# Regrouping the attention heads across score, softmax and value stages, with one more Vector-engine wait in the gated mix

A Trainium2 kernel in raw Bass, reviewed for correctness before it was run.

## The reference

~~~python
import jax
import jax.numpy as jnp
from jax import lax
import numpy as np
D_MODEL = 1024
BATCH = 1
SEQ = 256
DEPTH = 1
EPS = 1e-6
ROPE_THETA = 10000.0
Q_BLOCK = 128
A_HEADS = 8
A_HEAD_DIM = 64
A_WIDTH = A_HEADS * A_HEAD_DIM
MOBA_BLOCK = 256
MOBA_TOPK = 3
B_HEADS = 8
B_NOPE = 64
B_ROPE = 32
B_QK = B_NOPE + B_ROPE
B_V = 64
B_Q_RANK = 384
B_KV_RANK = 256
B_WIDTH = B_HEADS * B_V
D_FF = 4 * D_MODEL
IN_SPLITS = (A_WIDTH, A_WIDTH, A_WIDTH, B_Q_RANK, B_KV_RANK, B_ROPE, D_MODEL, D_MODEL)
IN_WIDTH = sum(IN_SPLITS)
kernel_name = "hybrid_gated_moba_mla_block"
def rmsnorm(x, g):
    xf = x.astype(jnp.float32)
    y = xf * lax.rsqrt(jnp.mean(xf * xf, axis=-1, keepdims=True) + EPS)
    return (y * g.astype(jnp.float32)).astype(x.dtype)
def rope(x, pos):
    half = x.shape[-1] // 2
    inv_freq = jnp.power(ROPE_THETA, -jnp.arange(half, dtype=jnp.float32) / half)
    ang = pos.astype(jnp.float32)[:, None] * inv_freq[None, :]
    cos = jnp.cos(ang)[None, :, None, :]
    sin = jnp.sin(ang)[None, :, None, :]
    xf = x.astype(jnp.float32)
    x1, x2 = xf[..., :half], xf[..., half:]
    return jnp.concatenate([x1 * cos - x2 * sin, x2 * cos + x1 * sin], axis=-1).astype(x.dtype)
def moba_attention(q, k, v):
    b, h, s, dh = q.shape
    nb = -(-s // MOBA_BLOCK)
    pad = nb * MOBA_BLOCK - s
    padw = ((0, 0), (0, 0), (0, pad), (0, 0))
    kb = jnp.pad(k, padw).reshape(b, h, nb, MOBA_BLOCK, dh)
    vb = jnp.pad(v, padw).reshape(b, h, nb, MOBA_BLOCK, dh)
    k_mean = jnp.mean(kb.astype(jnp.float32), axis=3)
    topk = min(MOBA_TOPK, nb)
    scale = dh ** -0.5
    bi = jnp.arange(b)[:, None, None, None]
    hi = jnp.arange(h)[None, :, None, None]
    blk_ids = jnp.arange(nb)
    in_blk = jnp.arange(MOBA_BLOCK)
    def one_chunk(c):
        start = c * Q_BLOCK
        qc = lax.dynamic_slice_in_dim(q, start, Q_BLOCK, axis=2)
        qpos = start + jnp.arange(Q_BLOCK)
        qblk = start // MOBA_BLOCK
        gate = jnp.einsum('bhtd,bhnd->bhtn', qc.astype(jnp.float32), k_mean)
        gate = jnp.where(blk_ids < qblk, gate, -jnp.inf)
        _, sel = lax.top_k(gate, topk)
        valid = sel < qblk
        k_sel = kb[bi, hi, sel]
        v_sel = vb[bi, hi, sel]
        k_own = lax.dynamic_index_in_dim(kb, qblk, axis=2, keepdims=False)
        v_own = lax.dynamic_index_in_dim(vb, qblk, axis=2, keepdims=False)
        own_mask = (qblk * MOBA_BLOCK + in_blk)[None, :] <= qpos[:, None]
        s_sel = jnp.einsum('bhtd,bhtkld->bhtkl', qc, k_sel,
                           preferred_element_type=jnp.float32) * scale
        s_sel = jnp.where(valid[..., None], s_sel, -jnp.inf)
        s_own = jnp.einsum('bhtd,bhld->bhtl', qc, k_own,
                           preferred_element_type=jnp.float32) * scale
        s_own = jnp.where(own_mask, s_own, -jnp.inf)
        scores = jnp.concatenate(
            [s_sel.reshape(b, h, Q_BLOCK, topk * MOBA_BLOCK), s_own], axis=-1)
        p = jax.nn.softmax(scores, axis=-1).astype(v.dtype)
        p_sel = p[..., :topk * MOBA_BLOCK].reshape(b, h, Q_BLOCK, topk, MOBA_BLOCK)
        p_own = p[..., topk * MOBA_BLOCK:]
        return (jnp.einsum('bhtkl,bhtkld->bhtd', p_sel, v_sel)
                + jnp.einsum('bhtl,bhld->bhtd', p_own, v_own))
    out = lax.map(one_chunk, jnp.arange(s // Q_BLOCK))
    return jnp.moveaxis(out, 0, 2).reshape(b, h, s, dh)
def mla_attention(q_nope, q_rope, k_nope, k_rope, v):
    b, h, s, _ = q_nope.shape
    scale = B_QK ** -0.5
    kpos = jnp.arange(s)
    def one_chunk(c):
        start = c * Q_BLOCK
        qn = lax.dynamic_slice_in_dim(q_nope, start, Q_BLOCK, axis=2)
        qr = lax.dynamic_slice_in_dim(q_rope, start, Q_BLOCK, axis=2)
        qpos = start + jnp.arange(Q_BLOCK)
        sc = (jnp.einsum('bhtd,bhsd->bhts', qn, k_nope, preferred_element_type=jnp.float32)
              + jnp.einsum('bhtd,bsd->bhts', qr, k_rope, preferred_element_type=jnp.float32)) * scale
        sc = jnp.where(kpos[None, :] <= qpos[:, None], sc, -jnp.inf)
        p = jax.nn.softmax(sc, axis=-1).astype(v.dtype)
        return jnp.einsum('bhts,bhsd->bhtd', p, v)
    out = lax.map(one_chunk, jnp.arange(s // Q_BLOCK))
    return jnp.moveaxis(out, 0, 2).reshape(b, h, s, v.shape[-1])
def setup_inputs(seed: int = 0) -> dict:
    key = jax.random.key(seed)
    ks = jax.random.split(key, 15)
    def dense(k, fan_in, shape):
        return jax.random.normal(k, shape, jnp.float32) * fan_in ** -0.5
    def gain(k, shape):
        return 1.0 + 0.02 * jax.random.normal(k, shape, jnp.float32)
    return {
        "x": jax.random.normal(ks[0], (BATCH, SEQ, D_MODEL), jnp.float32),
        "g_mix": gain(ks[1], (DEPTH, D_MODEL)),
        "w_in": dense(ks[2], D_MODEL, (DEPTH, D_MODEL, IN_WIDTH)),
        "b_gate": 0.02 * jax.random.normal(ks[3], (DEPTH, 2, D_MODEL), jnp.float32),
        "g_cq": gain(ks[4], (DEPTH, B_Q_RANK)),
        "w_q_up": dense(ks[5], B_Q_RANK, (DEPTH, B_Q_RANK, B_HEADS * B_QK)),
        "g_ckv": gain(ks[6], (DEPTH, B_KV_RANK)),
        "w_kv_up": dense(ks[7], B_KV_RANK, (DEPTH, B_KV_RANK, B_HEADS * (B_NOPE + B_V))),
        "w_o_a": dense(ks[8], A_WIDTH, (DEPTH, A_WIDTH, D_MODEL)),
        "w_o_b": dense(ks[9], B_WIDTH, (DEPTH, B_WIDTH, D_MODEL)),
        "w_out": dense(ks[10], D_MODEL, (DEPTH, D_MODEL, D_MODEL)),
        "g_mlp": gain(ks[11], (DEPTH, D_MODEL)),
        "w_ff1": dense(ks[12], D_MODEL, (DEPTH, D_MODEL, D_FF)),
        "w_ff2": dense(ks[13], D_FF, (DEPTH, D_FF, D_MODEL)),
        "g_final": gain(ks[14], (D_MODEL,)),
    }
def reference(x, g_mix, w_in, b_gate, g_cq, w_q_up, g_ckv, w_kv_up, w_o_a, w_o_b,
              w_out, g_mlp, w_ff1, w_ff2, g_final):
    b, s, _ = x.shape
    pos = jnp.arange(s)
    offsets = [int(o) for o in np.cumsum(IN_SPLITS)[:-1]]
    for l in range(DEPTH):
        h = rmsnorm(x, g_mix[l])
        proj = jnp.einsum('bsd,de->bse', h, w_in[l])
        qa, ka, va, cq, ckv, kr, gate_a, gate_b = jnp.split(proj, offsets, axis=-1)
        qa = rope(qa.reshape(b, s, A_HEADS, A_HEAD_DIM), pos).transpose(0, 2, 1, 3)
        ka = rope(ka.reshape(b, s, A_HEADS, A_HEAD_DIM), pos).transpose(0, 2, 1, 3)
        va = va.reshape(b, s, A_HEADS, A_HEAD_DIM).transpose(0, 2, 1, 3)
        o_a = moba_attention(qa, ka, va).transpose(0, 2, 1, 3).reshape(b, s, A_WIDTH)
        qb = jnp.einsum('bsr,re->bse', rmsnorm(cq, g_cq[l]), w_q_up[l]).reshape(b, s, B_HEADS, B_QK)
        q_nope = qb[..., :B_NOPE].transpose(0, 2, 1, 3)
        q_rope = rope(qb[..., B_NOPE:], pos).transpose(0, 2, 1, 3)
        kv = jnp.einsum('bsr,re->bse', rmsnorm(ckv, g_ckv[l]), w_kv_up[l]).reshape(
            b, s, B_HEADS, B_NOPE + B_V)
        k_nope = kv[..., :B_NOPE].transpose(0, 2, 1, 3)
        v_b = kv[..., B_NOPE:].transpose(0, 2, 1, 3)
        k_rope = rope(kr[:, :, None, :], pos)[:, :, 0, :]
        o_b = mla_attention(q_nope, q_rope, k_nope, k_rope, v_b).transpose(0, 2, 1, 3).reshape(
            b, s, B_WIDTH)
        y_a = jnp.einsum('bse,ed->bsd', o_a, w_o_a[l])
        y_b = jnp.einsum('bse,ed->bsd', o_b, w_o_b[l])
        g_a = jax.nn.sigmoid(gate_a + b_gate[l, 0])
        g_b = jax.nn.sigmoid(gate_b + b_gate[l, 1])
        x = x + jnp.einsum('bsd,de->bse', g_a * y_a + g_b * y_b, w_out[l])
        h2 = rmsnorm(x, g_mlp[l])
        u = jax.nn.relu(jnp.einsum('bsd,df->bsf', h2, w_ff1[l]))
        x = x + jnp.einsum('bsf,fd->bsd', u * u, w_ff2[l])
    return rmsnorm(x, g_final)
_drawn_inputs = setup_inputs
def setup_inputs(seed=0):
    import zlib
    import numpy as np
    out = dict(_drawn_inputs(seed))
    spreads = {}
    factors = {'g_mix': 8.0, 'b_gate': 8.0, 'g_cq': 8.0, 'g_ckv': 8.0, 'g_mlp': 9.054, 'g_final': 8.278}
    for name, (base, spread) in spreads.items():
        noise = np.random.default_rng([zlib.crc32(name.encode()), seed]).standard_normal(out[name].shape)
        drawn = base * np.exp(spread * noise) if base else spread * noise
        out[name] = jnp.asarray(drawn.astype(out[name].dtype))
    for name, factor in factors.items():
        out[name] = (out[name] * factor).astype(out[name].dtype)
    return out
~~~

## The kernel before

This version failed with a data race:

~~~text
PsumBankConflict: PSUM bank conflict (core 0): PE WRITE(ps) and the earlier PE WRITE(ps) both use PSUM bank 4, partitions 0-31, and nothing orders them: the earlier instruction is PE instruction #399 and engine PE is only synchronized with PE instructions through #372. PSUM collision: two Tensor Engine matmuls from different row tiles (stationary operands at SBUF partitions 0 and 64, tiling mode 64x128) write the same PSUM bank quadrant (partitions 0-127 and 0-127) without ordering. The PE array runs different row tiles of one tiling mode concurrently; on trn2 this is NRT error 1004 (PSUM_COLLISION) at 4 or more fp32 columns per matmul and silently wrong sums at 1-2 columns. Order the two with a semaphore wait, or put them on different banks. (neuron-cc's scheduler fences such pairs, in a pass concourse does not run; Tile serializes the accesses to each PSUM bank.)
Prior Instruction I-1623 :  PE Matmult wait:S[qkT_ready]>=10 out=[dt.float32@ps_set+2048:[[4096, 128], [1, 128]]] in=[dt.float32@qkT_a_set+1024:[[2048, 64], [1, 128]], dt.float32@qkT_a_set:[[2048, 64], [1, 128]]] start_tensor_calc=True stop_tensor_calc=False tile_size=(64, 128) tile_position=(0, 0) 
Current Instruction I-1625 :  PE Matmult out=[dt.float32@ps_set+2176:[[4096, 128], [1, 128]]] in=[dt.float32@qkT_a_set+132096:[[2048, 64], [1, 128]], dt.float32@qkT_a_set+131072:[[2048, 64], [1, 128]]] start_tensor_calc=True stop_tensor_calc=False tile_size=(64, 128) tile_position=(64, 0) 
~~~

Parts that the change does not touch are left out, as marked.

~~~python
from contextlib import ExitStack
import numpy as np
import concourse.bass as bass
from concourse import mybir
F32 = mybir.dt.float32
F32R = mybir.dt.float32r
BF16 = mybir.dt.bfloat16
ALU = mybir.AluOpType
ACT = mybir.ActivationFunctionType
AX_X = mybir.AxisListType.X
P = 128
SEQ, D = 256, 1024
TT = SEQ // P
KT = D // P
A_HEADS, A_DIM = 8, 64
A_WIDTH = A_HEADS * A_DIM
B_HEADS, B_NOPE, B_ROPE, B_V = 8, 64, 32, 64
B_QK = B_NOPE + B_ROPE
Q_RANK, KV_RANK = 384, 256
D_FF = 4 * D
EPS = 1e-6
ROPE_THETA = 10000.0
SCALE_A = float(A_DIM) ** -0.5
SCALE_B = float(B_QK) ** -0.5
MASKED = -3.0e38
HALF = 512
COL_QA, COL_KA, COL_VA = 0, A_WIDTH, 2 * A_WIDTH
COL_CQ = 3 * A_WIDTH
COL_CKV = COL_CQ + Q_RANK
CKV_W = KV_RANK + B_ROPE
COL_GATE = COL_CKV + CKV_W
CQ, CKV, KA, QA, VA, QB0, QB1, KVB0, KVB1, GATE0 = range(10)
NGATE = 2 * D // HALF
CHUNKS = GATE0 + NGATE
SHAPE = {CQ: (Q_RANK, KT), CKV: (CKV_W, KT), KA: (HALF, KT), QA: (HALF, KT), VA: (HALF, KT),
         QB0: (4 * B_QK, 3), QB1: (4 * B_QK, 3), KVB0: (HALF, 2), KVB1: (HALF, 2)}
SHAPE.update({GATE0 + n: (HALF, KT) for n in range(NGATE)})
SLOTS = 4
SLOT_W = 2048
UNITS_OF = {}
_u = 0
for _c in range(CHUNKS):
    _n = 2 if SHAPE[_c][1] == KT else 1
    UNITS_OF[_c] = (_u, _n, SHAPE[_c][1] // _n)
    _u += _n
U_GATE = UNITS_OF[GATE0][0]
U_WO = _u
U_OUT = U_WO + 4
U_FF = U_OUT + 4
FF_CHUNKS = D_FF // HALF
UNITS = U_FF + 4 * FF_CHUNKS
AHEAD = SLOTS - 1
GROUPS = [(path, t, h, 4 >> t) for path in range(2) for t in range(TT) for h in range(0, 8, 4 >> t)]
NG = len(GROUPS)
G_SLOT = 1
STEPS = 4 * NGATE
O_GROUP = [max(g for g in range(NG) if GROUPS[g][:2] == (path, t)) for path in range(2) for t in range(TT)]
O_STEP = [g + G_SLOT + 3 for g in O_GROUP]
QK_BANK = (7, 4, 5, 6)
Y_BANK = (2, 0, 2, 0)
ROW_BANK = (2, 3, 0, 1)
def rope_tables(dim):
    half = dim // 2
    inv = np.power(np.float32(ROPE_THETA), -np.arange(half, dtype=np.float32) / np.float32(half))
    ang = np.arange(SEQ, dtype=np.float32)[:, None] * inv.astype(np.float32)[None, :]
    cos, sin = np.cos(ang).astype(np.float32), np.sin(ang).astype(np.float32)
    c = np.concatenate([cos, cos], axis=1).reshape(TT, P, dim).transpose(1, 0, 2)
    s = np.concatenate([-sin, sin], axis=1).reshape(TT, P, dim).transpose(1, 0, 2)
    return np.ascontiguousarray(np.stack([c, s], axis=1))
def hybrid_block(nc, x, g_mix, w_in, b_gate, g_cq, w_q_up, g_ckv, w_kv_up, w_o_a, w_o_b, w_out,
                 g_mlp, w_ff1, w_ff2, g_final, rope_a, rope_b, out):
    x_v = x[0].rearrange("(t p) d -> p t d", p=P)
    out_v = out[0].rearrange("(t p) d -> p t d", p=P)
    w_in_v = w_in[0].rearrange("(k p) n -> p k n", p=P)
    w_q_v = w_q_up[0].rearrange("(k p) n -> p k n", p=P)
    w_kv_v = w_kv_up[0].rearrange("(k p) n -> p k n", p=P)
    w_o_v = [w_o_a[0].rearrange("(k p) n -> p k n", p=P), w_o_b[0].rearrange("(k p) n -> p k n", p=P)]
    w_out_v = w_out[0].rearrange("(k p) n -> p k n", p=P)
    w1_v = w_ff1[0].rearrange("(k p) n -> p k n", p=P)
    with ExitStack() as ctx:
        def sb(name, shape, dt):
            return ctx.enter_context(nc.sbuf_tensor(name, shape, dt))
        def sem(name):
            return ctx.enter_context(nc.semaphore(name))
        raw = sb("raw", [P, SLOTS, SLOT_W], F32)
        whi = sb("whi", [P, SLOTS, SLOT_W], F32R)
        wlo = sb("wlo", [P, SLOTS, SLOT_W], F32R)
        xs = sb("xs", [P, TT, D], F32)
        xT_hi = sb("xT_hi", [P, KT, SEQ], F32R)
        xT_lo = sb("xT_lo", [P, KT, SEQ], F32R)
        lat_hi = sb("lat_hi", [P, 8, SEQ], F32R)
        lat_lo = sb("lat_lo", [P, 8, SEQ], F32R)
        gates = sb("gates", [P, TT, 2 * D], F32)
        v_a = sb("v_a", [P, TT, A_WIDTH], F32)
        v_b = sb("v_b", [P, TT, B_HEADS * B_V], F32)
# ... lines 96 to 110 left out
        rstd = sb("rstd", [P, 16], F32)
        negmax = sb("negmax", [P, NG, 4], F32)
        rowsum = sb("rowsum", [P, 4, 8], F32)
        rrow = sb("rrow", [P, 4, 8], F32)
        ps = ctx.enter_context(nc.psum_tensor("ps", [P, 8, HALF], F32))
        N_MIX, N_CQ, N_CKV, N_MLP, N_FIN = 0, 2, 4, 6, 8
        R_QA, R_QB = 10, 12
        SSQ_MLP, SSQ_FIN = 6, 10
# ... lines 119 to 121 left out
        g_fin_row = qkT_b[:, 1, 4:8, :].rearrange("p a b -> p (a b)")
        oT_hi = lat_hi[:, :, :].rearrange("p (path k) s -> p path k s", path=2)
        oT_lo = lat_lo[:, :, :].rearrange("p (path k) s -> p path k s", path=2)
        final_rows = qkT_b[:, 0, :, :].rearrange("p (t a) b -> p t (a b)", t=TT)
        x_landed = [sem(f"x_landed{t}") for t in range(TT)]
# ... lines 127 to 170 left out
        m_part = sem("m_part")
        m_rows = sem("m_rows")
        m_turned = sem("m_turned")
        mT_hi = sem("mT_hi")
# ... lines 175 to 189 left out
        ACT_READ = {CQ: (lat_rows, 2), CKV: (lat_rows, 4), VA: (act_read, 2), QB0: (rows_act, 2),
                    QB1: (rows_act, 4), KVB0: (rows_act, 6), KVB1: (rows_act, 8)}
        DVE_READ = {CKV: (krope_done, 2), KA: (rows_dve, 2), QA: (rows_dve, 4), QB0: (rows_dve, 6),
# ... lines 193 to 206 left out
        def unit_source(u):
# ... lines 208 to 218 left out
            if u < U_OUT:
                n, path = divmod(u - U_WO, 2)
                return w_o_v[path][:, :, n * HALF:(n + 1) * HALF]
            n, k = divmod(u - U_OUT, 2)
            return w_out_v[:, 4 * k:4 * k + 4, n * HALF:(n + 1) * HALF]
# ... lines 224 to 317 left out
        RSTD_MIX, RSTD_QA, RSTD_CQ, RSTD_QB, RSTD_CKV, RSTD_MLP, RSTD_FIN = 1, 2, 3, 4, 5, 6, 8
        @block.scalar
        def _(act):
# ... lines 321 to 332 left out
            def squares(src, n, col, junk):
                nc.scalar.activation(junk, src, ACT.Square, accum_out=ssq[:, col:col + 1]).then_inc(ssq_done, 1)
            def chunk(c, t):
                act.wait_ge(chunk_done, TT * c + t + 1)
                return ps[:, 2 * (c % 2) + t, 0:SHAPE[c][0]]
            def qkT_copy(e):
                act.wait_ge(qk_turned, e + 1)
                bank = QK_BANK[e % 4]
                src = ps[:, bank, :].rearrange("p (b s) -> p b s", b=4)
                if e < 4:
                    which, t = 1 - e // 2, e % 2
# ... lines 344 to 369 left out
            for k in range(KT):
                if k % 2 == 0:
                    act.wait_ge(x_turned, k // 2 + 1)
                copy(xT_hi[:, k, :], ps[:, 4 + k // 2, (k % 2) * SEQ:(k % 2 + 1) * SEQ],
                     gcol[:, k:k + 1]).then_inc(xT_hi_done, 1)
                if k == 1:
# ... lines 376 to 384 left out
            for t in range(TT):
                copy(cq_rows[:, t, :], chunk(CQ, t), rstd[:, N_MIX + t:N_MIX + t + 1]).then_inc(lat_rows, 1)
            act.wait_ge(lat_rows, 2)
            for t in range(TT):
                squares(cq_rows[:, t, :], Q_RANK, N_CQ + t, prob[:, 2 + t, 0:Q_RANK])
            high_unit(5)
            high_unit(6)
            for t in range(TT):
                copy(ckv_rows[:, t, :], chunk(CKV, t)[:, 0:KV_RANK],
                     rstd[:, N_MIX + t:N_MIX + t + 1]).then_inc(lat_rows, 1)
            act.wait_ge(lat_rows, 4)
            for t in range(TT):
                squares(ckv_rows[:, t, :], KV_RANK, N_CKV + t, prob[:, 2 + t, 0:KV_RANK])
            high_unit(7)
            for k in range(5):
                if k % 2 == 0:
                    act.wait_ge(latT, k // 2 + 1)
                copy(lat_hi[:, k, :], ps[:, 4 + k // 2, (k % 2) * SEQ:(k % 2 + 1) * SEQ],
                     gcol[:, KT + k:KT + k + 1]).then_inc(latT_hi, 1)
            high_unit(8)
            high_unit(9)
            high_unit(10)
            qkT_copy(0)
            qkT_copy(1)
            high_unit(11)
            high_unit(12)
            qkT_copy(2)
            qkT_copy(3)
            for t in range(TT):
                copy(v_a[:, t, :], chunk(VA, t), rstd[:, N_MIX + t:N_MIX + t + 1]).then_inc(act_read, 1)
            high_unit(13)
            up_both(QB0)
            high_unit(14)
            up_both(QB1)
            high_unit(15)
            qkT_copy(4)
            qkT_copy(5)
            up_both(KVB0)
            high_unit(16)
            qkT_copy(6)
            qkT_copy(7)
            def exps(g):
                path, t, h0, nh = GROUPS[g]
                keys = P * (t + 1)
                act.wait_ge(max_ready, g + 1)
                if g >= 2:
                    act.wait_ge(p_turned, g - 1)
                for i in range(nh):
                    e = nc.scalar.activation(prob[:, g % 2, i * keys:(i + 1) * keys],
                                             ps[:, 4 + g % 2, i * keys:(i + 1) * keys], ACT.Exp,
                                             bias=negmax[:, g, i:i + 1],
                                             accum_out=rowsum[:, 2 * path + t, h0 + i:h0 + i + 1])
                e.then_inc(p_ready, 1)
            def tanh_rows(q):
                for t in range(TT):
                    act.wait_ge(gate_lin, TT * q + t + 1)
                    nc.scalar.activation(gates[:, t, q * HALF:(q + 1) * HALF],
                                         gates[:, t, q * HALF:(q + 1) * HALF], ACT.Tanh,
                                         scale=0.5).then_inc(gate_done, 1)
            def oT_high(j):
                path, t = divmod(j, 2)
                act.wait_ge(o_turned, j + 1)
                copy(oT_hi[:, path, :, t * P:(t + 1) * P],
                     ps[:, 6, :].rearrange("p (b s) -> p b s", b=4)).then_inc(oT_hi_done, 1)
            for s in range(STEPS):
                if s == 0:
                    up_both(KVB1)
                if s < 2:
                    qkT_copy(8 + 2 * s)
                    qkT_copy(9 + 2 * s)
                if s in O_STEP:
                    oT_high(O_STEP.index(s))
                if 0 <= s - G_SLOT < NG:
                    exps(s - G_SLOT)
                if s % 4 == 0 and s:
                    tanh_rows(s // 4 - 1)
                high(U_GATE + AHEAD + s // 2, s % 2)
            tanh_rows(NGATE - 1)
            def turned_high(j, done, ready, t, half, scale=1.0):
                act.wait_ge(done, j + 1)
                copy(xT_hi[:, 4 * half:4 * half + 4, t * P:(t + 1) * P],
                     ps[:, 4 + j, :].rearrange("p (b s) -> p b s", b=4), scale).then_inc(ready, 1)
            high_unit(25)
            turned_high(0, m_turned, mT_hi, 0, 0, 0.5)
            turned_high(1, m_turned, mT_hi, 0, 1, 0.5)
            high_unit(26)
            high_unit(27)
            turned_high(2, m_turned, mT_hi, 1, 0, 0.5)
            high_unit(28)
            high_unit(29)
            turned_high(3, m_turned, mT_hi, 1, 1, 0.5)
            def res_squares(i, done, col):
                act.wait_ge(done, i + 1)
                t, n = divmod(i, 2)
# ... lines 479 to 503 left out
            def relu(c, p):
                act.wait_ge(u_done, c * 2 + p + 1)
                nc.scalar.activation(prob[:, p, :], ps[:, 4 + p, :], ACT.Relu).then_inc(u_relu, 1)
            def u_high(c, p):
                act.wait_ge(u_sq, c * 2 + p + 1)
# ... lines 509 to 530 left out
            for i in range(2 * TT):
                res_squares(i, fin_res, SSQ_FIN)
        @block.vector
        def _(dve):
            def low(u, h):
                s, w = u % SLOTS, unit_width(u) // 2
                dve.wait_ge(whi_ready, 2 * u + h + 1)
                nc.vector.tensor_tensor(wlo[:, s, h * w:(h + 1) * w], raw[:, s, h * w:(h + 1) * w],
                                        whi[:, s, h * w:(h + 1) * w].bitcast(F32),
                                        ALU.subtract).then_inc(wlo_ready, 1)
# ... lines 541 to 543 left out
            def chunk(c, t):
                dve.wait_ge(chunk_done, TT * c + t + 1)
                return ps[:, 2 * (c % 2) + t, 0:SHAPE[c][0]]
            n_rot = [0]
            def rotate(src, dst, tab, t, r, heads, dim, tmp_a, tmp_b, done, before):
                if before:
                    dve.wait_ge(done, before)
                half = dim // 2
                shape = dict(h=heads)
                a = tmp_a.rearrange("p (h n) -> p h n", **shape)
                b = tmp_b.rearrange("p (h n) -> p h n", **shape)
                cos, sin = bcast(tab[:, 0, t, :], heads), bcast(tab[:, 1, t, :], heads)
                nc.vector.scalar_tensor_tensor(out=a, in0=src, scalar=r, in1=cos, op0=ALU.mult, op1=ALU.mult)
                nc.vector.scalar_tensor_tensor(out=b[:, :, 0:half], in0=src[:, :, half:dim], scalar=r,
                                               in1=sin[:, :, 0:half], op0=ALU.mult, op1=ALU.mult)
                nc.vector.scalar_tensor_tensor(out=b[:, :, half:dim], in0=src[:, :, 0:half], scalar=r,
                                               in1=sin[:, :, half:dim], op0=ALU.mult,
                                               op1=ALU.mult).then_inc(rope_part, 1)
                n_rot[0] += 1
                dve.wait_ge(rope_part, n_rot[0])
                nc.vector.tensor_tensor(dst, a, b, ALU.add).then_inc(done, 1)
            def rotate_a(c):
                for t in range(TT):
# ... lines 567 to 580 left out
            def spread_kb(c):
                for t in range(TT):
                    slot = 2 * (c - KVB0) + t
                    dve.wait_ge(qk_turned, 4 + slot + 1)
                    dst = rows[:, slot, 0:4 * B_QK].rearrange("p (h n) -> p h n", h=4)[:, :, B_NOPE:B_QK]
                    nc.vector.tensor_copy(dst, bcast(k_rope[:, t, :], 4)).then_inc(rows_dve, 1)
            dve.wait_ge(gcol_landed, 48)
            for k in range(KT):
                dve.wait_ge(xT_hi_done, k // 2 * 2 + 2)
                nc.vector.scalar_tensor_tensor(out=xT_lo[:, k, :],
                                               in0=ps[:, 4 + k // 2, (k % 2) * SEQ:(k % 2 + 1) * SEQ],
                                               scalar=gcol[:, k:k + 1], in1=xT_hi[:, k, :].bitcast(F32),
                                               op0=ALU.mult, op1=ALU.subtract).then_inc(xT_lo_done, 1)
                if k == 1:
                    low_unit(0)
            for u in range(1, 7):
                low_unit(u)
            dve.wait_ge(tab_landed, 32)
            dve.wait_ge(rstd_done, RSTD_MIX)
            for t in range(TT):
                dve.wait_ge(lat_rows, 3 + t)
                rotate(chunk(CKV, t)[:, KV_RANK:CKV_W].rearrange("p (h n) -> p h n", h=1),
                       k_rope[:, t:t + 1, :], tab_b, t, rstd[:, N_MIX + t:N_MIX + t + 1], 1, B_ROPE,
                       k_tmp[:, 0, :], k_tmp[:, 1, :], krope_done, t)
            low_unit(7)
            for k in range(5):
                dve.wait_ge(latT_hi, min(k // 2 * 2 + 2, 5))
                nc.vector.scalar_tensor_tensor(out=lat_lo[:, k, :],
                                               in0=ps[:, 4 + k // 2, (k % 2) * SEQ:(k % 2 + 1) * SEQ],
                                               scalar=gcol[:, KT + k:KT + k + 1],
                                               in1=lat_hi[:, k, :].bitcast(F32),
                                               op0=ALU.mult, op1=ALU.subtract).then_inc(latT_lo, 1)
            low_unit(8)
            rotate_a(KA)
            low_unit(9)
            low_unit(10)
            dve.wait_ge(rstd_done, RSTD_QA)
            rotate_a(QA)
            low_unit(11)
            low_unit(12)
            low_unit(13)
            dve.wait_ge(rstd_done, RSTD_QB)
            rotate_qb(QB0)
            low_unit(14)
            rotate_qb(QB1)
            low_unit(15)
            dve.wait_ge(krope_done, 2)
            spread_kb(KVB0)
            low_unit(16)
            def row_max(g):
                path, t, h0, nh = GROUPS[g]
                dve.wait_ge(scored, g + 1)
                nc.vector.tensor_reduce(negmax[:, g, 0:nh],
                                        ps[:, 4 + g % 2, :].rearrange("p (h k) -> p h k", h=nh),
                                        AX_X, ALU.max, negate=True).then_inc(max_ready, 1)
            def pT_copy(g):
                dve.wait_ge(p_turned, g + 1)
                if g >= 2:
                    dve.wait_ge(pv_done, g - 1)
                nc.vector.tensor_copy(prob[:, 2 + g % 2, :], ps[:, 6, :]).then_inc(pT_ready, 1)
            def o_norm(j):
                g_last = O_GROUP[j]
                dve.wait_ge(p_ready, g_last + 1)
                nc.vector.reciprocal(rrow[:, j, :], rowsum[:, j, :]).then_inc(rrow_ready, 1)
                dve.wait_ge(rrow_ready, j + 1)
                dve.wait_ge(pv_done, g_last + 1)
                nc.vector.tensor_tensor(rows[:, j, :].rearrange("p (h n) -> p h n", h=8),
                                        ps[:, 7, :].rearrange("p (h n) -> p h n", h=8),
                                        rrow[:, j, :].unsqueeze(2).broadcast_to([P, 8, 64]),
                                        ALU.mult).then_inc(o_rows, 1)
            def oT_low(j):
                path, t = divmod(j, 2)
                dve.wait_ge(oT_hi_done, j + 1)
                nc.vector.tensor_tensor(oT_lo[:, path, :, t * P:(t + 1) * P],
                                        ps[:, 6, :].rearrange("p (b s) -> p b s", b=4),
                                        oT_hi[:, path, :, t * P:(t + 1) * P].bitcast(F32),
                                        ALU.subtract).then_inc(oT_lo_done, 1)
            def gate_rows(q):
                for t in range(TT):
                    g = gates[:, t, q * HALF:(q + 1) * HALF]
                    nc.vector.scalar_tensor_tensor(out=g, in0=chunk(GATE0 + q, t),
                                                   scalar=rstd[:, N_MIX + t:N_MIX + t + 1], in1=g,
                                                   op0=ALU.mult, op1=ALU.add).then_inc(gate_lin, 1)
            for s in range(STEPS):
                if s == 0:
                    spread_kb(KVB1)
                if 0 <= s - G_SLOT < NG:
                    row_max(s - G_SLOT)
                if s in O_STEP:
                    oT_low(O_STEP.index(s))
                if 0 <= s - G_SLOT - 1 < NG:
                    pT_copy(s - G_SLOT - 1)
                if s - G_SLOT - 2 in O_GROUP:
                    o_norm(O_GROUP.index(s - G_SLOT - 2))
                if s % 4 == 0 and s:
                    if s == 4:
                        dve.wait_ge(bias_landed, 32)
                    gate_rows(s // 4 - 1)
                low(U_GATE + AHEAD + s // 2, s % 2)
            gate_rows(NGATE - 1)
            n_part = [0]
            def gated(i):
                t, n = divmod(i, 2)
                for path in range(2):
                    q = 2 * path + n
                    dve.wait_ge(gate_done, TT * q + t + 1)
                    dve.wait_ge(y_done, 2 * i + path + 1)
                    m = nc.vector.scalar_tensor_tensor(out=prob[:, path, :],
                                                       in0=gates[:, t, q * HALF:(q + 1) * HALF],
                                                       scalar=1.0, in1=ps[:, Y_BANK[i] + path, :],
                                                       op0=ALU.add, op1=ALU.mult)
                m.then_inc(m_part, 1)
                dve.wait_ge(m_part, i + 1)
                nc.vector.tensor_tensor(rows[:, i, :], prob[:, 0, :], prob[:, 1, :], ALU.add)\
                    .then_inc(m_rows, 1)
            def turned_low(j, hi_done, ready, t, half, scale):
                dve.wait_ge(hi_done, j + 1)
                nc.vector.scalar_tensor_tensor(out=xT_lo[:, 4 * half:4 * half + 4, t * P:(t + 1) * P],
                                               in0=ps[:, 4 + j, :].rearrange("p (b s) -> p b s", b=4),
                                               scalar=scale,
                                               in1=xT_hi[:, 4 * half:4 * half + 4, t * P:(t + 1) * P].bitcast(F32),
                                               op0=ALU.mult, op1=ALU.subtract).then_inc(ready, 1)
            low_unit(25)
            gated(0)
            gated(1)
            turned_low(0, mT_hi, mT_lo, 0, 0, 0.5)
            gated(2)
            turned_low(1, mT_hi, mT_lo, 0, 1, 0.5)
            low_unit(26)
            low_unit(27)
            gated(3)
            turned_low(2, mT_hi, mT_lo, 1, 0, 0.5)
            low_unit(28)
            low_unit(29)
            turned_low(3, mT_hi, mT_lo, 1, 1, 0.5)
            def residual(i, done, ready):
                t, n = divmod(i, 2)
                dve.wait_ge(done, i + 1)
                xr = xs[:, t, n * HALF:(n + 1) * HALF]
                nc.vector.tensor_tensor(xr, ps[:, ROW_BANK[i], :], xr, ALU.add).then_inc(ready, 1)
            def h_norm(t):
                if t == 0:
                    dve.wait_ge(grow_landed, 32)
                dve.wait_ge(rstd_done, RSTD_MLP + t)
                dve.wait_ge(m_turned, 2 * t + 2)
                nc.vector.scalar_tensor_tensor(out=rows[:, 2 * t:2 * t + 2, :].rearrange("p a b -> p (a b)"),
                                               in0=xs[:, t, :], scalar=rstd[:, N_MLP + t:N_MLP + t + 1],
                                               in1=g_mlp_row, op0=ALU.mult, op1=ALU.mult)\
# ... lines 729 to 745 left out
            def low_ff(c, j, h):
                s, w = (U_FF + j) % SLOTS, SLOT_W // 2
                dve.wait_ge(whi_ready, c * 8 + 2 * (U_FF + j) + h + 1)
                nc.vector.tensor_tensor(wlo[:, s, h * w:(h + 1) * w], raw[:, s, h * w:(h + 1) * w],
                                        whi[:, s, h * w:(h + 1) * w].bitcast(F32),
                                        ALU.subtract).then_inc(wlo_ready, 1)
            def square(c, p):
                dve.wait_ge(u_relu, c * 2 + p + 1)
                nc.vector.scalar_tensor_tensor(out=prob[:, 2 + p, :], in0=ps[:, 4 + p, :], scalar=0.0,
                                               in1=prob[:, p, :], op0=ALU.max, op1=ALU.mult)\
                    .then_inc(u_sq, 1)
            def u_low(c, p):
                dve.wait_ge(uT_hi_done, c * 2 + p + 1)
                nc.vector.tensor_tensor(lat_lo[:, 2 * p:2 * p + 2, :].rearrange("p a b -> p (a b)"),
                                        prob[:, 2 + p, :],
                                        lat_hi[:, 2 * p:2 * p + 2, :].rearrange("p a b -> p (a b)").bitcast(F32),
# ... lines 762 to 778 left out
            for t in range(TT):
# ... lines 780 to 783 left out
                for n in range(2):
                    cols = slice(n * HALF, (n + 1) * HALF)
                    nc.vector.scalar_tensor_tensor(out=final_rows[:, t, cols], in0=xs[:, t, cols],
                                                   scalar=rstd[:, N_FIN + t:N_FIN + t + 1],
                                                   in1=g_fin_row[:, cols], op0=ALU.mult, op1=ALU.mult)\
                        .then_inc(fin_rows, 1)
        @block.tensor
        def _(pe):
# ... lines 792 to 795 left out
            def turn(bank, srcs, width, done):
                for b, src in enumerate(srcs):
                    m = nc.tensor.transpose(ps[0:width, bank, b * P:(b + 1) * P], src, ident[:, :])
                m.then_inc(done, 1)
            def blocks(ap, w=P):
                return [ap[:, b * w:(b + 1) * w] for b in range(4)]
            def proj(c, k):
# ... lines 803 to 813 left out
                for t in range(TT):
                    m = product(ps[:, 2 * (c % 2) + t, 0:w],
                                a_hi[:, k0 + k, t * P:(t + 1) * P], a_lo[:, k0 + k, t * P:(t + 1) * P],
                                whi[:, u % SLOTS, k % kts * w:(k % kts + 1) * w],
# ... lines 818 to 832 left out
                    turn(QK_BANK[e % 4], blocks(rows[:, slot, 0:4 * B_QK], B_QK), B_QK, qk_turned)
                else:
                    turn(QK_BANK[e % 4], blocks(rows[:, slot, :]), P, qk_turned)
            def turn_latents():
                pe.wait_ge(lat_rows, 4)
                tiles = [cq_rows[:, :, k * P:(k + 1) * P] for k in range(3)] + \
                        [ckv_rows[:, :, k * P:(k + 1) * P] for k in range(2)]
                turn(4, [tiles[k][:, t, :] for k in (0, 1) for t in range(TT)], P, latT)
                turn(5, [tiles[k][:, t, :] for k in (2, 3) for t in range(TT)], P, latT)
                turn(6, [tiles[k][:, t, :] for k in (4,) for t in range(TT)], P, latT)
            pe.wait_ge(const_ready, 3)
            for t in range(TT):
                pe.wait_ge(x_landed[t], 16)
            for b in range(4):
                turn(4 + b, [xs[:, t, k * P:(k + 1) * P] for k in (2 * b, 2 * b + 1) for t in range(TT)],
                     P, x_turned)
            for k in range(KT):
                pe.wait_ge(xT_lo_done, k + 1)
                proj(CQ, k)
            proj_all(CKV)
            proj_all(KA, 0, 6)
            turn_latents()
            proj_all(KA, 6)
            proj_all(QA, 0, 6)
            pe.wait_ge(latT_lo, 2)
            turn_qk(0)
            turn_qk(1)
            proj_all(QA, 6)
            proj_all(VA, 0, 6)
            pe.wait_ge(latT_lo, 5)
            turn_qk(2)
            turn_qk(3)
            proj_all(VA, 6)
            proj_all(QB0)
            proj_all(QB1)
            turn_qk(4)
            turn_qk(5)
            proj_all(KVB0)
            turn_qk(6)
            turn_qk(7)
            proj_all(KVB1)
            def scores(g):
                path, t, h0, nh = GROUPS[g]
                keys, bank = P * (t + 1), 4 + g % 2
                if g < 2:
                    pe.wait_ge(qkT_ready, (10, 11)[g])
                else:
                    pe.wait_ge(p_ready, g - 1)
                if g == NG // 2:
                    pe.wait_ge(qkT_ready, 12)
                for i in range(nh):
                    h = h0 + i
                    dst = ps[:, bank, i * keys:(i + 1) * keys]
                    if path == 0:
                        b = h % 2 * A_DIM
                        q, k = (qkT_a[b:b + A_DIM, w, h // 2, :] for w in range(2))
                    else:
                        q, k = (qkT_b[0:B_QK, w, h, :] for w in range(2))
                    nc.tensor.matmul(dst, q[:, t * P:(t + 1) * P], k[:, 0:keys], start=True, stop=False)
                    m = nc.tensor.matmul(dst[:, t * P:keys], ident_h[:, :], causal[:, :], start=False, stop=True)
                m.then_inc(scored, 1)
            def turn_p(g):
                pe.wait_ge(p_ready, g + 1)
                if g == 0:
                    pe.wait_ge(qkT_ready, 12)
                else:
                    pe.wait_ge(pT_ready, g)
                if g - 2 in O_GROUP:
                    pe.wait_ge(oT_lo_done, O_GROUP.index(g - 2) + 1)
                turn(6, blocks(prob[:, g % 2, :]), P, p_turned)
            def values(g):
                path, t, h0, nh = GROUPS[g]
                pe.wait_ge(pT_ready, g + 1)
                if g == 0:
                    pe.wait_ge(act_read, 2)
                if g == NG // 2:
                    pe.wait_ge(rows_act, 8)
                if g - 1 in O_GROUP:
                    pe.wait_ge(o_rows, O_GROUP.index(g - 1) + 1)
                v = (v_a, v_b)[path]
                for i in range(nh):
                    h = h0 + i
                    for kb in range(t + 1):
                        b = i * (t + 1) + kb
                        m = nc.tensor.matmul(ps[:, 7, h * 64:(h + 1) * 64], prob[:, 2 + g % 2, b * P:(b + 1) * P],
                                             v[:, kb, h * 64:(h + 1) * 64], start=(kb == 0), stop=(kb == t))
                m.then_inc(pv_done, 1)
            def turn_o(j):
                pe.wait_ge(o_rows, j + 1)
                pe.wait_ge(pT_ready, min(O_GROUP[j] + 2, NG))
                turn(6, blocks(rows[:, j, :]), P, o_turned)
            for s in range(STEPS):
                c, k = GATE0 + s // 4, 2 * (s % 4)
                if 0 <= s - G_SLOT < NG:
                    if s >= 2:
                        scores(s - G_SLOT)
                proj(c, k)
                if s == 0:
                    turn_qk(8)
                    turn_qk(9)
                if 0 <= s - G_SLOT - 1 < NG:
                    turn_p(s - G_SLOT - 1)
                proj(c, k + 1)
                if s == 1:
                    turn_qk(10)
                    turn_qk(11)
                    scores(0)
                if 0 <= s - G_SLOT - 1 < NG:
                    values(s - G_SLOT - 1)
                if s + 1 in O_STEP:
                    turn_o(O_STEP.index(s + 1))
            def mixer_out(i):
                t, n = divmod(i, 2)
                for path in range(2):
                    u = U_WO + 2 * n + path
                    if t == 0:
                        pe.wait_ge(wlo_ready, 2 * u + 2)
                    if path == 0:
                        if i == 0:
                            pe.wait_ge(oT_lo_done, 4)
                            pe.wait_ge(gate_lin, TT * (NGATE - 1))
                        elif i == 1:
                            pe.wait_ge(gate_lin, TT * NGATE)
                        else:
                            pe.wait_ge(m_part, i - 1)
                    for k in range(4):
                        m = product(ps[:, Y_BANK[i] + path, :], oT_hi[:, path, k, t * P:(t + 1) * P],
                                    oT_lo[:, path, k, t * P:(t + 1) * P],
                                    whi[:, u % SLOTS, k * HALF:(k + 1) * HALF],
                                    wlo[:, u % SLOTS, k * HALF:(k + 1) * HALF], k == 0, k == 3)
                    m.then_inc(y_done, 1)
            def turn_m(i):
                pe.wait_ge(m_rows, i + 1)
                if i == 0:
                    pe.wait_ge(p_ready, NG)
                turn(4 + i, blocks(rows[:, i, :]), P, m_turned)
            def out_proj(i, k0, k1):
                t, n = divmod(i, 2)
                for k in range(k0, k1):
                    u = U_OUT + 2 * n + k // 4
                    if t == 0 and k % 4 == 0:
                        pe.wait_ge(wlo_ready, 2 * u + 2)
                    m = product(ps[:, ROW_BANK[i], :], xT_hi[:, k, t * P:(t + 1) * P], xT_lo[:, k, t * P:(t + 1) * P],
                                whi[:, u % SLOTS, k % 4 * HALF:(k % 4 + 1) * HALF],
                                wlo[:, u % SLOTS, k % 4 * HALF:(k % 4 + 1) * HALF], k == 0, k == KT - 1)
# ... lines 978 to 1001 left out
            def mlp_in(p, tok):
                s = (U_FF + p) % SLOTS
                for f in range(2):
                    for k in range(KT):
                        w = slice(k * 256 + f * P, k * 256 + (f + 1) * P)
                        m = product(ps[:, 4 + p, f * SEQ + tok.start:f * SEQ + tok.stop], whi[:, s, w], wlo[:, s, w],
                                    xT_hi[:, k, tok], xT_lo[:, k, tok], k == 0, k == KT - 1)
                return m
            def mlp_out(c, p, first, last):
# ... lines 1011 to 1014 left out
                for t in range(TT):
                    order = [(f, n) for n in range(2) for f in range(2)] if end else \
                            [(f, n) for f in range(2) for n in range(2)]
                    for f, n in order:
                        w = slice(f * D + n * HALF, f * D + (n + 1) * HALF)
                        a = (slice(None), 2 * p + f, slice(t * P, (t + 1) * P))
                        m = product(ps[:, ROW_BANK[2 * t + n], :], lat_hi[a], lat_lo[a], whi[:, s, w], wlo[:, s, w],
                                    first and p == 0 and f == 0, end and f == 1)
                        if end and f == 1:
# ... lines 1024 to 1047 left out
_INS = ["x", "g_mix", "w_in", "b_gate", "g_cq", "w_q_up", "g_ckv", "w_kv_up", "w_o_a", "w_o_b", "w_out",
        "g_mlp", "w_ff1", "w_ff2", "g_final"]
_OUTS = [((1, SEQ, D), "float32")]
def kernel(**inputs):
# ... lines 1052 to 1057 left out
    for name, value in given:
        a = np.ascontiguousarray(value)
        arrays[f"in_{name}_dram"] = a
        args.append(nc.dram_tensor(f"in_{name}_dram", a.shape, mybir.dt.from_np(a.dtype), kind="ExternalInput").ap())
    for i, (shape, dtype) in enumerate(_OUTS):
        dt = mybir.dt.from_np(np.dtype(dtype))
        args.append(nc.dram_tensor(f"out_{i}_dram", shape, dt, kind="ExternalOutput").ap())
# ... lines 1065 to 1068 left out
~~~

## The change

The change stops score matmuls from the two 64-row halves of the PE array from landing in one PSUM bank within a group. `HEAD_ORDER` puts even heads before odd heads, so every path-0 group draws its operands from one partition half. Each group now carries its tuple of heads, and the score, max, exp and value stages take the local slot `i` and the real head `h` from it. The gated mix also waits for its previous sum before it refills the two `prob` rows.

~~~diff
--- before.py
+++ after.py
@@ -49,9 +49,11 @@
 U_FF = U_OUT + 4
 FF_CHUNKS = D_FF // HALF
 UNITS = U_FF + 4 * FF_CHUNKS
 AHEAD = SLOTS - 1
-GROUPS = [(path, t, h, 4 >> t) for path in range(2) for t in range(TT) for h in range(0, 8, 4 >> t)]
+HEAD_ORDER = (0, 2, 4, 6, 1, 3, 5, 7)
+GROUPS = [(path, t, HEAD_ORDER[h:h + (4 >> t)]) for path in range(2) for t in range(TT)
+          for h in range(0, 8, 4 >> t)]
 NG = len(GROUPS)
 G_SLOT = 1
 STEPS = 4 * NGATE
 O_GROUP = [max(g for g in range(NG) if GROUPS[g][:2] == (path, t)) for path in range(2) for t in range(TT)]
@@ -423,18 +425,18 @@
             high_unit(16)
             qkT_copy(6)
             qkT_copy(7)
             def exps(g):
-                path, t, h0, nh = GROUPS[g]
+                path, t, heads = GROUPS[g]
                 keys = P * (t + 1)
                 act.wait_ge(max_ready, g + 1)
                 if g >= 2:
                     act.wait_ge(p_turned, g - 1)
-                for i in range(nh):
+                for i, h in enumerate(heads):
                     e = nc.scalar.activation(prob[:, g % 2, i * keys:(i + 1) * keys],
                                              ps[:, 4 + g % 2, i * keys:(i + 1) * keys], ACT.Exp,
                                              bias=negmax[:, g, i:i + 1],
-                                             accum_out=rowsum[:, 2 * path + t, h0 + i:h0 + i + 1])
+                                             accum_out=rowsum[:, 2 * path + t, h:h + 1])
                 e.then_inc(p_ready, 1)
             def tanh_rows(q):
                 for t in range(TT):
                     act.wait_ge(gate_lin, TT * q + t + 1)
@@ -627,12 +629,12 @@
             dve.wait_ge(krope_done, 2)
             spread_kb(KVB0)
             low_unit(16)
             def row_max(g):
-                path, t, h0, nh = GROUPS[g]
+                path, t, heads = GROUPS[g]
                 dve.wait_ge(scored, g + 1)
-                nc.vector.tensor_reduce(negmax[:, g, 0:nh],
-                                        ps[:, 4 + g % 2, :].rearrange("p (h k) -> p h k", h=nh),
+                nc.vector.tensor_reduce(negmax[:, g, 0:len(heads)],
+                                        ps[:, 4 + g % 2, :].rearrange("p (h k) -> p h k", h=len(heads)),
                                         AX_X, ALU.max, negate=True).then_inc(max_ready, 1)
             def pT_copy(g):
                 dve.wait_ge(p_turned, g + 1)
                 if g >= 2:
@@ -680,8 +682,10 @@
             gate_rows(NGATE - 1)
             n_part = [0]
             def gated(i):
                 t, n = divmod(i, 2)
+                if i:
+                    dve.wait_ge(m_rows, i)
                 for path in range(2):
                     q = 2 * path + n
                     dve.wait_ge(gate_done, TT * q + t + 1)
                     dve.wait_ge(y_done, 2 * i + path + 1)
@@ -871,18 +875,17 @@
             turn_qk(6)
             turn_qk(7)
             proj_all(KVB1)
             def scores(g):
-                path, t, h0, nh = GROUPS[g]
+                path, t, heads = GROUPS[g]
                 keys, bank = P * (t + 1), 4 + g % 2
                 if g < 2:
                     pe.wait_ge(qkT_ready, (10, 11)[g])
                 else:
                     pe.wait_ge(p_ready, g - 1)
                 if g == NG // 2:
                     pe.wait_ge(qkT_ready, 12)
-                for i in range(nh):
-                    h = h0 + i
+                for i, h in enumerate(heads):
                     dst = ps[:, bank, i * keys:(i + 1) * keys]
                     if path == 0:
                         b = h % 2 * A_DIM
                         q, k = (qkT_a[b:b + A_DIM, w, h // 2, :] for w in range(2))
@@ -900,19 +903,18 @@
                 if g - 2 in O_GROUP:
                     pe.wait_ge(oT_lo_done, O_GROUP.index(g - 2) + 1)
                 turn(6, blocks(prob[:, g % 2, :]), P, p_turned)
             def values(g):
-                path, t, h0, nh = GROUPS[g]
+                path, t, heads = GROUPS[g]
                 pe.wait_ge(pT_ready, g + 1)
                 if g == 0:
                     pe.wait_ge(act_read, 2)
                 if g == NG // 2:
                     pe.wait_ge(rows_act, 8)
                 if g - 1 in O_GROUP:
                     pe.wait_ge(o_rows, O_GROUP.index(g - 1) + 1)
                 v = (v_a, v_b)[path]
-                for i in range(nh):
-                    h = h0 + i
+                for i, h in enumerate(heads):
                     for kb in range(t + 1):
                         b = i * (t + 1) + kb
                         m = nc.tensor.matmul(ps[:, 7, h * 64:(h + 1) * 64], prob[:, 2 + g % 2, b * P:(b + 1) * P],
                                              v[:, kb, h * 64:(h + 1) * 64], start=(kb == 0), stop=(kb == t))
~~~

## The check

The check is the build for the chip, then a run in the instruction-level simulator with its race detector on. The run must end, and the outputs must be finite and agree with the reference within bounds. The ways it can end:

A. it passes
B. a data race: two accesses to the same memory (SBUF, PSUM or DRAM) that nothing orders, a PSUM bank conflict among them
C. a semaphore race: a wait that different increments can meet, or an increment or clear that is not ordered with a wait and can change what the wait sees
D. deadlock or hang: instructions wait on each other for ever, whether the build finds the cycle, the simulator stops, or the run times out
E. NaN or inf turns up in an output or on the way
F. wrong values: finite, but they differ from the reference by more than the check allows
G. a read of memory that was never written or still holds another tile's data, or an access out of bounds
H. the build refuses the kernel: no space, an operand or instruction that the hardware rules do not allow, or a check of the builder such as low-precision accumulation
I. the chip stops the program with an error

## The review, before the run

**Row tiles in the score banks (highest risk).** `b = h % 2 * A_DIM` picks the row tile. The new path-0 groups are:
- g0 (0,2,4,6), bank 4, rows 0
- g1 (1,3,5,7), bank 5, rows 64
- g2 (0,2), bank 4, rows 0
- g3 (4,6), bank 5, rows 0
- g4 (1,3), bank 4, rows 64
- g5 (5,7), bank 5, rows 64

No group mixes tiles. Two pairs of groups change tile within a bank: g1→g3 in bank 5 and g2→g4 in bank 4.

`scores(4)` waits `p_ready >= 3`, which is `exps(2)`. That waited `max_ready >= 3`, then `scored >= 3`, which sits on the last matmul of g2. `scores(3)` reaches the end of g1 the same way.

Each path-0 score matmul is followed by a K=128 mask matmul into the same bank, in another tiling mode. The earlier report passed over that instruction (I-1624) and named I-1623 against I-1625, so this pair is not what the detector objects to. The Trainium skill's PSUM page describes the row-tile collision for tiles of one tiling mode. Path 1 has K=96 at partition 0, so it never changes row tile.

**First use of banks 4 to 7.** `QK_BANK` puts e=8,9,10,11 in banks 7,4,5,6. `scores(0)` and `scores(1)` wait `qkT_ready` 10 and 11, and `turn_p(0)` waits 12. `values(0)` follows these. All four banks are drained before reuse.

**Index consistency.** Slot `i` indexes the score columns, `negmax[:, g, i]`, the `prob` columns and the transposed block `b = i * (t + 1) + kb`. Head `h` indexes the Q/K operands, `rowsum[..., h:h + 1]`, the columns of `v` and `ps[:, 7, h * 64:(h + 1) * 64]`. `o_norm` reads bank 7 and `rrow` in head order, so the permutation cancels. Widths are 4×128 at t=0 and 2×256 at t=1, and `row_max` uses `h=len(heads)`.

**Accumulation bits.** Each head in bank 7 finishes its `kb` loop before the next `start`. Each score slot finishes its mask add before the next `start`. Clearing the bank's bits loses no data.

**Counts.** NG stays 12. `GROUPS[g][:2] == (path, t)` still works, so O_GROUP is 1, 5, 7, 11 and O_STEP is 5, 9, 11, 15. `scored`, `max_ready`, `p_ready`, `p_turned`, `pT_ready` and `pv_done` still rise once per group.

**Banks 6 and 7 in the loop.** `turn_p(g)` waits `pT_ready >= g`, and `oT_lo_done` when g-2 closes a set. `turn_o(j)` waits `pT_ready >= min(O_GROUP[j] + 2, NG)`. `values(g)` waits `o_rows` when g-1 closes a set. At PE step 4, `values(2)` waits `o_rows >= 1`; DVE step 4 runs `pT_copy(2)` and then `o_norm(0)`, neither of which needs anything later from PE. There is no cycle.

**`prob` reuse.** `exps(g)` waits `p_turned >= g - 1`, and `pT_copy(g)` waits `pv_done >= g - 1`. `gated(0)` waits `y_done`, which follows every `turn_p` on PE.

**The gated wait.** `gated(i)` rewrites `prob[:, 0:2]`, which the preceding `ALU.add` reads. `m_part` covers only the multiplies, not that read. `dve.wait_ge(m_rows, i)` covers it: DVE alone raises `m_rows`, once per call, so waits of 1, 2 and 3 are met by instructions already issued. The Trainium skill's VectorE page warns against relying on the pipeline drain for data hazards on one engine, so a semaphore is the right form.

**Mixer banks.** `mixer_out` waits `gate_lin` 6 for banks 2/3 and 8 for banks 0/1, then `m_part` 1 and 2. `turn_m(0)` waits `p_ready >= NG`.

**Numerics and build.** The masked scores, row maxima and fp32 operands are the same values in another order. No visible four-way unpack of `GROUPS` remains.

**Least trusted.** The tail of the run: the output projection and MLP scheduling are partly hidden, and the previous run stopped before reaching them. One case is `u_low` reading `prob[:, 2 + p, :]` before the next `square` rewrites it. An unordered pair there would be another race.

Chances: A 71%, B 15%, C 2%, D 3%, E 1%, F 4%, G 2%, H 1%, I 1%.

Forecast: A.

## The result

The version passed the check.

## Why

The earlier run decides the main point. Its report names two PE writes of `ps` in bank 4, from row tiles (0, 0) and (64, 0) with tile size (64, 128). The destinations are `ps_set+2048` and `ps_set+2176`, which are columns 0 and 128 of that bank. Those are the slots of heads 0 and 1 in the old first group, where `b = h % 2 * A_DIM` alternated between 0 and 64.

`HEAD_ORDER = (0, 2, 4, 6, 1, 3, 5, 7)` removes the alternation. At t=0 the groups are (0,2,4,6) and (1,3,5,7). At t=1 they are (0,2), (4,6), (1,3) and (5,7). The score matmuls of every path-0 group use one row tile.

Three reuses of a bank within path 0 still change the tile: g1 to g3 in bank 5, g2 to g4 in bank 4, and g3 to g5 in bank 5. Each goes through `pe.wait_ge(p_ready, g - 1)`. For g5 the wait is 4, which `exps(3)` supplies. That call waited for `max_ready` 4, and `row_max(3)` waited for `scored` 4, which the last matmul of g3 raises. The same chain with smaller numbers covers g3 and g4. It also protects the scores in the bank until ScalarE has read them.

Inside a group a 64-row score matmul and the full-height `ident_h` matmul still share a bank. The passing run shows that the detector accepts this.

The permutation stays consistent because slot `i` and head `h` are kept apart. Scores, `negmax`, `prob` and `b = i * (t + 1) + kb` use the slot. Operands, `rowsum[..., h:h + 1]`, `v` and `ps[:, 7, h * 64:(h + 1) * 64]` use the head. `o_norm` then reads sums and values in head order.

NG remains 12 and `GROUPS[g][:2]` still gives path and token tile. `O_GROUP` therefore remains 1, 5, 7, 11, and no semaphore total moves.

In the mix, `dve.wait_ge(m_rows, i)` orders the previous `ALU.add`, which reads both `prob` rows, before the next multiplies rewrite them. Call i has i earlier increments in DVE's own stream, so the wait can always be met.

Small slips that would break it (not run):
- The order (0, 2, 1, 3, 4, 6, 5, 7) would serve the pairs at t=1. It would make the first t=0 group (0,2,1,3) and put both row tiles in bank 4 again.
- Writing `rowsum` at a head's position in `HEAD_ORDER` instead of at `h` would store head 2's sum under head 1 and give finite wrong values.
- Using `h` in place of `i` in `b` would pick the wrong block of `prob` (head 2 in the first group) or a slice past the row's four blocks (heads 4 and 6).

The evidence does not settle whether the `m_rows` wait was needed. The earlier report names only the PSUM conflict, and no run shown has the new groups without the wait. For `gated(1)` the lines shown give no other order after the add of `gated(0)`. The rest of the MLP scheduling is partly left out, and for it the pass is the only evidence.

## On a chip

A chip run is not shown. The Trainium skill's "PSUM — Partial Sum Buffer" page reports collisions between row tiles of one tiling mode, and nothing shown measures the kernel's remaining mix of a 64-row matmul and a full-height mask matmul in one bank. The pass therefore rests on the detector's model for that pair.

## The review in hindsight

The forecast was right. The deciding step was to list each group with its bank and row half, conclude "No group mixes tiles", and then follow `p_ready` back through `max_ready` to `scored`. It also used the earlier report well, by noting that the mask matmul between the two named instructions drew no complaint.

One enumeration was incomplete. The review says "Two pairs of groups change tile within a bank: g1→g3 in bank 5 and g2→g4 in bank 4." Its own list has g3 on rows 0 and g5 on rows 64, both in bank 5, so there is a third pair. The same wait covers it, with `p_ready` at 4, so the conclusion stands, but that pair was not closed in writing.

The support for the `m_rows` wait was also stretched. The VectorE page that the review cites measures a read after a write on one engine, while the hazard here is a write after a read. The wait is sound as an order, but that page does not show that leaving it out would fail.

## What to carry to other kernels

When matmuls with K of 64 or less share a PSUM bank, write down for each one its bank and the start partition of its stationary operand, and check every change of row tile both inside a group and at each reuse of the bank. Where the tile changes between two matmuls of one tiling mode, find the semaphore chain that starts at the last matmul of the earlier row tile or at a later one, or an explicit drain between the two. When work is reordered to avoid such a conflict, label every index as a local slot or a real item, and check that the last reader uses the same labels.
